# A change to a kernel

A Trainium2 kernel in raw Bass. Each change is traced through the code before it is run; then its result is given, and at the end why.

## The inputs

From the reference program:

~~~python
D_MODEL = 1024
BATCH = 1
SEQ = 512
DEPTH = 1
MEM_TOKENS = 256
D_FF = 2816
NORM_EPS = 1e-6
GDN_HEADS = 4
GDN_HEAD_DIM = 128
GDN_WIDTH = GDN_HEADS * GDN_HEAD_DIM
GDN_CONV = 4
GDN_CHUNK = 64
MOBA_HEADS = 4
MOBA_HEAD_DIM = 64
MOBA_WIDTH = MOBA_HEADS * MOBA_HEAD_DIM
MOBA_BLOCK = 256
MOBA_TOPK = 3
MOBA_Q_BLOCK = 128
MEM_HEADS = 4
MEM_HEAD_DIM = 64
MEM_WIDTH = MEM_HEADS * MEM_HEAD_DIM
D_MIX = GDN_WIDTH + MOBA_WIDTH + MEM_WIDTH
IN_SPLITS = (GDN_WIDTH, GDN_WIDTH, GDN_WIDTH, GDN_WIDTH, GDN_HEADS, GDN_HEADS,
             MOBA_WIDTH, MOBA_WIDTH, MOBA_WIDTH, MEM_WIDTH)
kernel_name = "hymba_gdn_moba_macaron_layer"
_drawn_inputs = setup_inputs
def setup_inputs(seed: int = 0) -> dict:
    key = jax.random.key(seed)
    ks = jax.random.split(key, 24)
    f32 = jnp.float32
    L = DEPTH
    d_in = sum(IN_SPLITS)
    def dense(k, fan_in, fan_out):
        return jax.random.normal(k, (L, fan_in, fan_out), f32) * fan_in ** -0.5
    def gain(k, n):
        return 1.0 + 0.02 * jax.random.normal(k, (L, n), f32)
    dt = jnp.exp(jax.random.uniform(ks[8], (L, GDN_HEADS), f32, math.log(1e-3), math.log(1e-1)))
    return {
        "x": jax.random.normal(ks[0], (BATCH, SEQ, D_MODEL), f32),
        "mem": jax.random.normal(ks[1], (BATCH, MEM_TOKENS, D_MODEL), f32),
        "ffn1_norm": gain(ks[2], D_MODEL),
        "ffn1_w_gate": dense(ks[3], D_MODEL, D_FF),
        "ffn1_w_up": dense(ks[4], D_MODEL, D_FF),
        "ffn1_w_down": dense(ks[5], D_FF, D_MODEL),
        "mix_norm": gain(ks[6], D_MODEL),
        "w_in": dense(ks[7], D_MODEL, d_in),
        "gdn_conv_w": jax.random.normal(ks[9], (L, GDN_CONV, 3 * GDN_WIDTH), f32) * GDN_CONV ** -0.5,
        "gdn_a_log": jnp.log(jax.random.uniform(ks[10], (L, GDN_HEADS), f32, 1.0, 16.0)),
        "gdn_dt_bias": dt + jnp.log(-jnp.expm1(-dt)),
        "gdn_out_norm": gain(ks[11], GDN_HEAD_DIM),
        "moba_q_norm": gain(ks[12], MOBA_HEAD_DIM),
        "moba_k_norm": gain(ks[13], MOBA_HEAD_DIM),
        "mem_norm": gain(ks[14], D_MODEL),
        "w_mem_kv": dense(ks[15], D_MODEL, 2 * MEM_WIDTH),
        "mem_q_norm": gain(ks[16], MEM_HEAD_DIM),
        "mem_k_norm": gain(ks[17], MEM_HEAD_DIM),
        "w_out": dense(ks[18], D_MIX, D_MODEL),
        "ffn2_norm": gain(ks[19], D_MODEL),
        "ffn2_w_gate": dense(ks[20], D_MODEL, D_FF),
        "ffn2_w_up": dense(ks[21], D_MODEL, D_FF),
        "ffn2_w_down": dense(ks[22], D_FF, D_MODEL),
    }
def setup_inputs(seed=0):
    import zlib
    import numpy as np
    out = dict(_drawn_inputs(seed))
    spreads = {}
    factors = {'ffn1_norm': 5.773,
     'mix_norm': 4.022,
     'gdn_out_norm': 20.352,
     'moba_q_norm': 196.241,
     'moba_k_norm': 144.86,
     'mem_norm': 32.981,
     'mem_q_norm': 27.458,
     'mem_k_norm': 33.616,
     'ffn2_norm': 34.517}
    for name, (base, spread) in spreads.items():
        noise = np.random.default_rng([zlib.crc32(name.encode()), seed]).standard_normal(out[name].shape)
        drawn = base * np.exp(spread * noise) if base else spread * noise
        out[name] = __import__('jax').numpy.asarray(drawn.astype(out[name].dtype))
    for name, factor in factors.items():
        out[name] = (out[name] * factor).astype(out[name].dtype)
    return out
~~~

## The kernel

This version passes the check below. Parts that the changes do not touch are left out, as marked.

~~~python
from contextlib import ExitStack
import concourse.bass as bass
from concourse import mybir
F32 = mybir.dt.float32
F32R = mybir.dt.float32r
ALU = mybir.AluOpType
ACT = mybir.ActivationFunctionType
AX = mybir.AxisListType
P = 128
T = 512
NC_ = T // P
D = 1024
KD = D // P
M = 256
MC = M // P
FG = 2816 // 256
H = 4
DH = 64
EPS = 1e-6
SCALE = DH ** -0.5
LEVELS = 7
# ... lines 22 to 28 stand in the diff
U_OUT = U_IN + 12
UNITS = U_FFN[1] + 3 * FG
RAW = 2
RING = 3
EARLY = 4
C_ID, C_UP, C_ONE, C_NEG, C_LEV = 0, P, 2 * P, 3 * P, 4 * P
C_IDC = C_LEV + (LEVELS - 1) * DH
C_REL = C_IDC + DH
C_SEL = C_REL + T
C_N = C_SEL + 2
S_G1, S_GM, S_G2, S_GMEM = 0, KD, 2 * KD, 3 * KD
S_CONV = 4 * KD
S_OG = S_CONV + 12 * 4
S_MQ, S_MK, S_CQ, S_CK = S_OG + 1, S_OG + 2, S_OG + 3, S_OG + 4
S_ALOG = S_OG + 5
S_DT = S_ALOG + H
S_N = S_DT + H
def build(nc, stream, x_in, mem_in, ab_in, small_in, const_in, out):
    with ExitStack() as ctx:
        arena_bytes = 208 * 1024
        arena = ctx.enter_context(nc.sbuf_tensor("arena", [P, (arena_bytes - 600) // 4], F32))
        base = (nc.sbuf_base - arena_bytes + 600 + 255) // 256 * 256
        cursor = [base]
        def place(name, shape, dt=F32, at=None):
            size = 4
            for n in shape[1:]:
                size *= n
            if at is None:
                at = cursor[0]
                cursor[0] += (size + 31) // 32 * 32
            return nc.alloc_sbuf_tensor_at(name, shape, dt, offset=at), at, at + (size + 31) // 32 * 32
        def sem(name):
            return ctx.enter_context(nc.semaphore(name))
        x, _, _ = place("x", [P, KD, T])
        ahi, a_hi0, _ = place("ahi", [P, KD, T], F32R)
        alo, a_lo0, _ = place("alo", [P, KD, T], F32R)
        raw, _, _ = place("raw", [P, RAW, 2048])
        whi, whi_at, _ = place("whi", [P, RING, 2048], F32R)
        wlo, wlo_at, _ = place("wlo", [P, RING, 2048], F32R)
        rbc, _, _ = place("rbc", [P, T])
        cst, _, _ = place("cst", [P, C_N])
        small, _, _ = place("small", [P, S_N])
        rtm, _, _ = place("rtm", [P, 3, NC_])
        rmem, _, _ = place("rmem", [P, 2, MC])
        msq_, _, _ = place("stat_mean", [P, 48])
        root, _, _ = place("stat_root", [P, 48])
        newt, _, _ = place("stat_newton", [P, 48])
        inv0, _, _ = place("stat_inv", [P, 48])
        rqk, _, _ = place("rqk", [P, 8, NC_])
        ratt, _, _ = place("ratt", [P, 6, NC_, 2])
        rmk, _, _ = place("rmk", [P, MC, H])
        gain_qk, _, _ = place("gain_qk", [P, 2])
        gates, _, _ = place("gates", [P, 16, 16])
        rowmax, _, _ = place("rowmax", [P, 4])
        negmax, _, _ = place("negmax", [P, 4])
        rowsum, _, _ = place("rowsum", [P, 4])
        rowinv, _, _ = place("rowinv", [P, 4])
        cursor[0] = (cursor[0] + 255) // 256 * 256
        mid = cursor[0]
        qkv, _, _ = place("qkv", [P, 12, T])
        z, z_at, _ = place("z", [P, H, T])
        mq, _, _ = place("mq", [P, 2, T])
        mk, _, _ = place("mk", [P, 2, T])
        cq, cq_at, _ = place("cq", [P, 2, T])
        mv, _, _ = place("mv", [P, NC_, M])
        ck, _, _ = place("ck", [P, 2, M])
        cv, _, _ = place("cv", [P, MC, M])
        kt, kt_at, _ = place("kt", [P, NC_, H, P])
        pt, pt_at, _ = place("pt", [P, NC_, H, P])
        xt, xt_at, _ = place("xt", [P, NC_, H, P])
        dec, dec_at, _ = place("dec", [P, H, P])
        at_, at_at, _ = place("at", [P, 2, H, P])
        abr, _, _ = place("abr", [P, MV], at=dec_at)
        abhi, _, nxt = place("abhi", [P, MV], F32R, at=at_at)
        ablo, _, _ = place("ablo", [P, MV], F32R, at=nxt)
        _, spare, _ = place("spare", [P, T])
        top = cursor[0]
        assert top <= base + arena_bytes - 600, (top, base + arena_bytes)
        cin, _, nxt = place("cin", [P, 2, T + 4], at=kt_at)
        sqk, _, _ = place("sqk", [P, 4, T], at=xt_at)
        sqa, _, _ = place("sqa", [P, 4, T], at=z_at)
# ... lines 110 to 117 left out
        mem_ptr, _, _ = place("mem_ptr", [P, 2, MC, P], at=xt_at + two)
# ... lines 119 to 121 left out
        rsb, _, nxt = place("rsb", [P, H, P], at=a_lo0)
        vsb, _, nxt = place("vsb", [P, H, P], at=nxt)
        state, _, _ = place("state", [P, 2, H, P], at=nxt)
        gbuf, _, nxt = place("gbuf", [P, 2, T], at=mid)
        hhi, _, nxt = place("hhi", [P, 4, T], F32R, at=nxt)
        hlo, _, nxt2 = place("hlo", [P, 4, T], F32R, at=nxt)
        sqx, _, _ = place("sqx", [P, KD, T], at=z_at)
        memx, _, nxt = place("memx", [P, KD, M], at=kt_at)
        memhi, _, nxt = place("memhi", [P, KD, M], F32R, at=nxt)
        memlo, _, nxt = place("memlo", [P, KD, M], F32R, at=nxt)
        memsq, _, _ = place("memsq", [P, KD, M], at=cq_at)
        warm, _, _ = place("warm", [P, T], F32R, at=mid)
        msum, _, nxt2 = place("msum", [P, M], at=nxt2)
        mksq, _, nxt2 = place("mksq", [P, 2, M], at=nxt2)
        ck_rows, _, _ = place("ck_rows", [P, MC, M], at=spare)
        assert nxt2 <= z_at
        ahi2, _, _ = place("ahi2", [P, KD, T], F32R, at=kt_at)
        alo2, _, _ = place("alo2", [P, KD, T], F32R, at=z_at)
        sqx2, _, nxt2 = place("sqx2", [P, KD, T], at=mid + 2 * T * 4)
        sum2_hi, sum2_lo, ones_r = (place(f"sum2_{i}", [P, T], F32R, at=nxt2 - (KD - i) * T * 4)[0] for i in (1, 2, 7))
        x_hi, x_lo, x_sq = (ahi, ahi, ahi2), (alo, alo, alo2), (sqx, sqx, sqx2)
        assert nxt <= top
        psum = [ctx.enter_context(nc.psum_tensor(f"bank{i}", [P, T], F32)) for i in range(8)]
# ... lines 145 to 151 left out
        def heads(bank):
            return psum[bank][:, :].rearrange("p (h t) -> p h t", h=H)
        def pairs_of(bank):
            return psum[bank][:, :].rearrange("p (j h t) -> p j h t", j=2, h=H)
# ... lines 156 to 164 left out
        def step(bank):
            return psum[bank][:, M:T].rearrange("p (j q t) -> p j q t", j=2, q=2)
# ... lines 167 to 232 left out
        def wslice(parts, u, k, c0, n, width):
            s = u % RING
            return parts[:, s, k * width + c0:k * width + c0 + n]
# ... lines 236 to 246 left out
        SCORE_BANKS, TURN_BANKS = (2, 3), (7, 0)
# ... lines 248 to 257 left out
        def _(sp):
            def part(u, c0, c1, done):
                sp.dma_start(raw[:, u % RAW, c0:c1], stream[u:u + 1, :, c0:c1].rearrange("o p n -> (o p) n")
                             ).then_inc(done, 16)
            sp.dma_start(small[:], small_in).then_inc(small_sem, 16)
            for i in range(NP):
                k0, k1 = PIECES[i], PIECES[i + 1]
# ... lines 265 to 290 left out
        def _(pool):
# ... lines 292 to 294 left out
            def split(u, count):
                pool.wait_ge(w_hi, count + 1)
                nc.gpsimd.tensor_tensor(wlo[:, u % RING, :], raw[:, u % RAW, :],
                                        whi[:, u % RING, :].bitcast(F32), ALU.subtract).then_inc(w_lo, 1)
# ... lines 299 to 305 left out
            def masks(pair, l):
# ... lines 307 to 310 left out
                elif l == 1:
# ... lines 312 to 341 left out
        def _(act):
            A = nc.scalar
            def weight_hi(u, count=None, loads=None):
# ... lines 345 to 349 left out
                A.activation(whi[:, u % RING, :], raw[:, u % RAW, :], ACT.Copy).then_inc(w_hi, 1)
# ... lines 351 to 360 left out
            def part_hi(u, c0, c1, landed, count, done):
                act.wait_ge(landed, count)
                A.activation(whi[:, u % RING, c0:c1], raw[:, u % RAW, c0:c1], ACT.Copy).then_inc(done, 1)
# ... lines 364 to 367 left out
            for i in range(NP):
                k0, k1 = PIECES[i], PIECES[i + 1]
# ... lines 370 to 442 left out
            for n in range(6):
# ... lines 444 to 448 left out
                for q in (2 * n, 2 * n + 1):
# ... lines 450 to 453 left out
                    elif q == 5:
                        qk_row_copy(0)
                    elif q == 7:
                        for t in (5, 6, 7, 4):
                            qk_square(t)
                    elif q == 9:
# ... lines 460 to 529 left out
            def result(p):
                c, t = divmod(p, 2)
                act.wait_ge(pv_done, NM + p + 1)
                A.activation(ahi[:, 4 + t, c * P:(c + 1) * P], psum[TURN_BANKS[0]][:, 0:P], ACT.Copy).then_inc(yb_hi, 1)
            def mem_result(t):
                act.wait_ge(ym_ready, NM)
                A.activation(ahi[:, 6 + t, :], cq[:, t, :], ACT.Copy).then_inc(ym_hi, 1)
# ... lines 537 to 682 left out
            for h in range(H):
# ... lines 684 to 686 left out
                A.activation(ahi[:, h, :], qkv[:, 8 + h, :], ACT.Copy).then_inc(y_hi, 1)
# ... lines 688 to 697 left out
        def _(dve):
# ... lines 699 to 707 left out
            def rsqrt(n, width, dst, done, c0=0):
# ... lines 709 to 714 left out
                V.scalar_tensor_tensor(out=dst, in0=t, scalar=1.5, in1=i0, op0=ALU.add,
                                       op1=ALU.mult).then_inc(done, 1)
# ... lines 717 to 721 left out
            def sum_tiles(sq, done):
                link(V.tensor_tensor(sq[:, 0:4, :], sq[:, 0:4, :], sq[:, 4:8, :], ALU.add))
                link(V.tensor_tensor(sq[:, 0:2, :], sq[:, 0:2, :], sq[:, 2:4, :], ALU.add))
                V.tensor_tensor(sq[:, 0, :], sq[:, 0, :], sq[:, 1, :], ALU.add).then_inc(done, 1)
# ... lines 726 to 765 left out
            def part_lo(u, c0, c1, split, count, done):
                dve.wait_ge(split, count)
                V.tensor_tensor(wlo[:, u % RING, c0:c1], raw[:, u % RAW, c0:c1],
                                whi[:, u % RING, c0:c1].bitcast(F32), ALU.subtract).then_inc(done, 1)
# ... lines 770 to 775 left out
            for i in range(NP):
                k0, k1 = PIECES[i], PIECES[i + 1]
# ... lines 778 to 1067 left out
            def result_low(p):
                c, t = divmod(p, 2)
                dve.wait_ge(yb_hi, p + 1)
                V.tensor_tensor(alo[:, 4 + t, c * P:(c + 1) * P], psum[TURN_BANKS[0]][:, 0:P],
                                ahi[:, 4 + t, c * P:(c + 1) * P].bitcast(F32), ALU.subtract).then_inc(yb_lo, 1)
            def mem_low_part(t):
                dve.wait_ge(ym_hi, t + 1)
                V.tensor_tensor(alo[:, 6 + t, :], cq[:, t, :], ahi[:, 6 + t, :].bitcast(F32),
# ... lines 1076 to 1242 left out
            for h in range(H):
# ... lines 1244 to 1248 left out
                if h >= 1:
                    dve.wait_ge(y_hi, h)
                    V.tensor_tensor(alo[:, h - 1, :], qkv[:, 7 + h, :], ahi[:, h - 1, :].bitcast(F32),
                                    ALU.subtract).then_inc(y_lo, 1)
            dve.wait_ge(y_hi, H)
            V.tensor_tensor(alo[:, H - 1, :], qkv[:, 11, :], ahi[:, H - 1, :].bitcast(F32),
# ... lines 1255 to 1266 left out
        def _(pe):
# ... lines 1268 to 1277 left out
            def wparts(u, k, c0, n, width):
                return wslice(whi, u, k, c0, n, width), wslice(wlo, u, k, c0, n, width)
            def x_stats(stage):
                pe.wait_ge(sum_ready, stage + 1)
                for c in range(NC_):
                    i = E.matmul(psum[STAT_BANKS[stage][0]][:, c:c + 1], x_sq[stage][:, 0, c * P:(c + 1) * P], ones[:, 0:1],
                                 start=True, stop=True)
                    if c == 0 and stage > 0:
                        i.then_inc(w_used, 1)
                i.then_inc(stat_done, 1)
            def x_sums(stage):
                pe.wait_ge(sum_ready, stage + 1)
                for e in range(2):
                    i = E.matmul(psum[STAT_BANKS[stage][0]][:], ones_r[:, 0:P],
                                 (sum2_hi, sum2_lo)[e][:], start=(e == 0),
                                 stop=(e == 1))
                i.then_inc(stat_done, 1)
            def spread(bank, c0, column):
                return E.matmul(psum[bank][:, c0:c0 + P], column, ident, start=True, stop=True)
            def spread_pair(bank, c0, two, used=False):
                for e in range(2):
                    i = E.matmul(psum[bank][e * DH:(e + 1) * DH, c0:c0 + P], two[:, e:e + 1].broadcast_to([P, DH]),
                                 ident, start=True, stop=True)
                    if used and e == 0:
                        i.then_inc(w_used, 1)
                return i
            def x_spread(stage):
                pe.wait_ge(rtm_ready, stage + 1)
                for c in range(NC_):
                    i = spread(STAT_BANKS[stage][1], c * P, rtm[:, stage, c:c + 1].broadcast_to([P, P]))
                i.then_inc(rbc_ps, 1)
            def mem_keys_values():
                for k in range(KD):
                    if k % 4 == 0:
                        pe.wait_ge(piece_lo, NP + 1 + k // 4)
                    if k == 2:
                        x_spread(0)
                    if k % 4 == 2:
                        pe.wait_ge(w_lo, U_MEM + 1 + k // 4)
                    pe.wait_ge(mem_lo, k + 1)
                    for c in range(MC):
                        i = split_product(psum[4 + c][:], wparts(U_MEM + k // 4, k % 4, 0, 2 * M, 2 * M),
                                          (memhi[:, k, c * P:(c + 1) * P], memlo[:, k, c * P:(c + 1) * P]),
                                          k, KD - 1, flip=True, used=c == 0 and k % 4 == 0)
                        if k == KD - 1:
                            i.then_inc(ck_ps, 1)
            def mem_stats():
                pe.wait_ge(mem_sum, 1)
                for c in range(MC):
                    i = E.matmul(psum[7][:, c:c + 1], msum[:, c * P:(c + 1) * P], ones[:, 0:1], start=True, stop=True)
                i.then_inc(mem_stat, 1)
            def ck_turn():
                pe.wait_ge(rmk_ready, 2)
                pe.wait_ge(r_ready, 2)
                for j in range(2):
                    for c in range(MC):
                        i = E.transpose(psum[CK_BANK][:, j * M + c * P:j * M + (c + 1) * P],
                                        ck_rows[:, c, j * P:(j + 1) * P], ident)
                i.then_inc(ckbc_ps, 1)
            def up_tile(u, a, bank, done, free=None, used=False, stage=0):
                if free is not None:
                    pe.wait_ge(*free)
                for k in range(KD):
                    i = split_product(psum[bank][:], wparts(u, k, a * P, P, 256),
                                      (x_hi[stage][:, k, :], x_lo[stage][:, k, :]), k, KD - 1, used=used and k == 0)
                return i.then_inc(done, 1)
            def down(u, b, free, last=False):
                for d in range(KD):
                    if d >= 4 or last:
                        pe.wait_ge(x_added, free + (d - 3))
                    for k in range(2):
                        i = split_product(psum[4 + d % 4][:], wparts(u, k, d * P, P, D),
                                          (hhi[:, 2 * b + k, :], hlo[:, 2 * b + k, :]), k, 1,
                                          used=d == 0 and k == 0)
                    i.then_inc(down_done, 1)
            def first_pair(u, bank, done):
                for k in range(KD):
                    if u == U_FIRST:
                        pe.wait_ge(a_hi, k + 1)
                        if k in PIECES[:NP - 1]:
# ... lines 1358 to 1365 stand in the diff
                    for a in range(2):
                        i = split_product(psum[bank + a][:], wparts(u, k, a * P, P, 256),
                                          (ahi[:, k, :], alo[:, k, :]), k, KD - 1,
                                          used=u > U_FIRST and k == 0 and a == 0)
                        if k == KD - 1:
                            i.then_inc(done, 1)
            def ffn(f, stage):
# ... lines 1373 to 1379 stand in the diff
                    pe.wait_ge(cst_in, 32)
                    x_stats(0)
                    mem_keys_values()
                else:
                    pe.wait_ge(w_lo, u0 + 1)
                    for k in range(KD):
                        pe.wait_ge(a_lo, KD * stage + k + 1)
                        i = split_product(psum[0][:], wparts(u0, k, 0, P, 256),
                                          (x_hi[stage][:, k, :], x_lo[stage][:, k, :]), k, KD - 1,
                                          used=k == 0)
                    i.then_inc(gate_done, 1)
                    up_tile(u0, 1, 1, gate_done, stage=stage)
                    pe.wait_ge(w_lo, u0 + 2)
                    for k in range(KD):
                        if k == KD // 2:
                            x_sums(stage)
                        i = split_product(psum[2][:], wparts(u0 + 1, k, 0, P, 256),
                                          (x_hi[stage][:, k, :], x_lo[stage][:, k, :]), k, KD - 1,
                                          used=k == 0)
                    i.then_inc(up_done, 1)
                    up_tile(u0 + 1, 1, 3, up_done, stage=stage)
                with pe.Fori(0, FG // 2) as j:
                    for b in range(2):
                        v = u0 + 2 + 3 * b
                        pe.wait_ge(w_lo, 6 * j + (v + 1))
                        for a in range(2):
                            up_tile(v, a, a, gate_done, (gate_scaled, 4 * j + (n0 + 2 * b + a + 1)), a == 0, stage)
                        pe.wait_ge(w_lo, 6 * j + (v + 2))
                        for a in range(2):
                            up_tile(v + 1, a, 2 + a, up_done, (h_done, 4 * j + (n0 + 2 * b + a + 1)), a == 0,
                                    stage)
                        pe.wait_ge(w_lo, 6 * j + (v + 3))
                        pe.wait_ge(h_lo, 4 * j + (n0 + 2 * b + 2))
                        pe.wait_ge(gate_scaled, 4 * j + (n0 + 2 * b + 4))
                        if f == 0 and b == 0:
                            pe.wait_ge(ck_raw, 2)
                            pe.wait_ge(ck_sq, 2)
                            pe.wait_ge(cv_raw, MC)
                        down(v + 2, b, 2 * KD * j + (d0 + KD * b))
                pe.wait_ge(w_lo, u0 + 3 * FG)
                pe.wait_ge(h_lo, n0 + 2 * FG)
                down(u0 + 3 * FG - 1, 0, d0 + KD * (FG - 1), last=True)
            ffn(0, 0)
            def in_part(q, n, a, k0, k1):
                if k0 == 0 and n >= 6:
                    pe.wait_ge(w_lo, U_IN + n + 1)
                if k0 == 0 and q >= 4:
                    pe.wait_ge(p_evac, q - 3 if q < 12 else q - 1 if q < 24 else q)
                for k in range(k0, k1):
                    i = split_product(psum[in_bank(q)][:], wparts(U_IN + n, k, a * P, P, 256),
                                      (ahi[:, k, :], alo[:, k, :]), k, KD - 1, used=n >= 2 and a == 0 and k == 0)
                if k1 == KD:
                    i.then_inc(p_done, 1)
            def in_tile(q, n, a):
                in_part(q, n, a, 0, KD)
            def mv_part(c, k0, k1):
                q = 12 + c
                if k0 == 0:
                    pe.wait_ge(w_lo, U_IN + 7)
                    pe.wait_ge(ab_lo, 1)
                    pe.wait_ge(p_evac, q - 3 if c < 2 else q - 1)
                for k in range(k0, k1):
                    w = wparts(U_IN + 6, k, 0, MV, MV) if k < KD - 1 else (abhi[:], ablo[:])
                    i = split_product(psum[in_bank(q)][:, 0:MV], w,
                                      (ahi[:, k, c * P:(c + 1) * P], alo[:, k, c * P:(c + 1) * P]),
                                      k, KD - 1, flip=True, used=c == 0 and k == 0)
                if k1 == KD:
                    i.then_inc(p_done, 1)
            def att_stats(i):
                pe.wait_ge(sqa_ready, i + 1)
                if i in (0, 2):
                    pe.wait_ge(mean_ready, 5 + i // 2)
                for c in range(NC_):
                    m = 2 * (stat_row(i) * NC_ + c)
                    ins = E.matmul(psum[7][:, m:m + 2], sqa[:, i % 4, c * P:(c + 1) * P], headsel,
                                   start=True, stop=True)
                ins.then_inc(sqa_used, 1)
            def qk_sums(g):
                pe.wait_ge(sqk_ready, 4 * g + 4)
                for j in range(4):
# ... lines 1460 to 1470 left out
            for n in range(6):
                pe.wait_ge(w_lo, U_IN + n + 1)
                if n == 0:
                    for k in range(KD):
                        pe.wait_ge(a_lo, KD + k + 1)
                        i = split_product(psum[0][:], wparts(U_IN, k, 0, P, 256), (ahi[:, k, :], alo[:, k, :]),
# ... lines 1477 to 1481 left out
                    continue
# ... lines 1483 to 1508 left out
            def prep_decay(c):
# ... lines 1510 to 1512 left out
                elif c == 1:
                    pe.wait_ge(qe_ready, 1)
                elif c == 2:
# ... lines 1516 to 1524 left out
            def prep(c):
# ... lines 1526 to 1530 left out
                elif c == 2:
                    pe.wait_ge(y_sb, 3 * LAST)
                elif c == 3:
# ... lines 1534 to 1660 left out
            def turn(p, e):
# ... lines 1662 to 1666 left out
                elif e == 0:
                    pe.wait_ge(yb_lo, p)
                elif p == 4:
                    pe.wait_ge(o_sb, 4)
                elif p >= 5:
                    pe.wait_ge(pt_sb, n_turn(p))
                for b in range(n):
                    bank, m = (TURN_BANKS[0], e * n + b) if p < 4 else (TURN_BANKS[e], b)
                    i = E.transpose(psum[bank][:, m * P:(m + 1) * P], prob[a % 4][:, b * P:(b + 1) * P], ident)
# ... lines 1676 to 1721 left out
            def scan_o(c):
# ... lines 1723 to 1726 left out
                elif c == 2:
# ... lines 1728 to 1920 left out
            def out_terms(d, ks, used=0):
                for k in ks:
                    terms = split_product(psum[4 + d % 4][:], wparts(U_OUT + d // 2, k, (d % 2) * P, P, 256),
                                          (ahi[:, k, :], alo[:, k, :]), order.index(k), KD - 1,
# ... lines 1925 to 2025 left out
~~~

## The check

Each version is built for the chip and then run in the instruction-level simulator with its race detector on. The run must end, and the outputs must be finite and agree with the reference within bounds. A version can fail by a data race, a semaphore race, a deadlock, NaN or inf, wrong values, a read of memory that it has not written, or a refusal by the build. The simulator fills memory that was never written with NaN and refuses most reads of bytes that still belong to an earlier tile.

## Change 1, to the kernel above

~~~diff
--- before.py
+++ after.py
@@ -22,7 +22,7 @@
 SLOPES = [2.0 ** (-8.0 * (h + 1) / H) for h in range(H)]
 U_FFN = [2, 2 + 3 * FG + 12 + 4]
 U_FIRST, U_MEM = 0, 2
-PIECES = [0, 2, 4, 6, 8]
+PIECES = [0, 1, 2, 4, 6, 8]
 NP = len(PIECES) - 1
 U_IN = 2 + 3 * FG
 MV = 256 + 8
@@ -1358,8 +1358,19 @@
                             pe.wait_ge(piece_lo, PIECES.index(k) + 1)
                         if k == PIECES[NP - 1]:
                             pe.wait_ge(w_lo, 1)
+                        for a in range(2):
+                            E.matmul(psum[bank + a][:], wslice(whi, u, k, a * P, P, 256), ahi[:, k, :],
+                                     start=(k == 0), stop=False)
+                            E.matmul(psum[bank + a][:], wslice(wlo, u, k, a * P, P, 256), ahi[:, k, :],
+                                     start=False, stop=False)
                         pe.wait_ge(a_lo, k + 1)
-                    elif k == 0:
+                        for a in range(2):
+                            i = E.matmul(psum[bank + a][:], wslice(whi, u, k, a * P, P, 256), alo[:, k, :],
+                                         start=False, stop=(k == KD - 1))
+                            if k == KD - 1:
+                                i.then_inc(done, 1)
+                        continue
+                    if k == 0:
                         pe.wait_ge(piece_lo, NP)
                     elif k == 4:
                         pe.wait_ge(w_lo, 2)
@@ -1373,7 +1384,7 @@
                 n0, u0, d0 = 2 * FG * f, U_FFN[f], KD * FG * f
                 if f == 0:
                     pe.wait_ge(warm_ready, 1)
-                    for _ in range(28):
+                    for _ in range(19):
                         E.matmul(psum[7][:], warm[:, 0:P], warm[:], start=True, stop=True)
                     first_pair(U_FIRST, 0, gate_done)
                     first_pair(U_FIRST + 1, 2, up_done)
~~~

### Trace

**Step 1: the diff, hunk by hunk.**
- Hunk 1 changes `PIECES` from `[0, 2, 4, 6, 8]` to `[0, 1, 2, 4, 6, 8]`, so `NP` goes from 4 to 5. It touches the piece loops of `sp`, `act` and `dve`, and the counts on `piece_lo`.
- Hunk 2 (`first_pair`): for `u == U_FIRST`, `split_product` gives way to explicit matmuls. The `whi`×`ahi` and `wlo`×`ahi` products now come before `pe.wait_ge(a_lo, k + 1)`, and `whi`×`alo` comes after it. PSUM banks are `bank` and `bank + 1`, and `done` is `gate_done`. The old `elif k == 0` becomes `if k == 0`, behind a `continue`.
- Hunk 3 cuts the warm-up matmuls into bank 7 from 28 to 19.

**Step 2: the pieces as a partition of unit 0.** The pairs (k0, k1) are (0,1), (1,2), (2,4), (4,6), (6,8). A k tile of the unit is 256 columns, because `wslice` gives `k * 256 + c0`. The pieces are then columns 0:256, 256:512, 512:1024, 1024:1536 and 1536:2048, if the loops scale k by 256 (those lines are left out). They cover 2048 columns with no gap or overlap. Constants such as `U_IN` and `U_FFN` do not use `NP`, so the unit numbering stays.

**Step 3: PE waits on `piece_lo` within unit 0.** The test `k in PIECES[:NP - 1]` now uses `[0, 1, 2, 4]`.
- k=0 waits for 1, k=1 for 2, k=2 for 3, and k=3 rests on the third piece (2,4).
- k=4 waits for 4, and k=5 rests on the piece (4,6).
- k=6 equals `PIECES[4]` and waits `w_lo` ≥ 1, which also covers k=7.

Every `wlo` slice read therefore has a wait on its own piece, in the same form as before: 0, 2, 4 with counts 1, 2, 3, then 6 on `w_lo`.

**Step 4: does the larger `NP` shift the later counts consistently?** Four pieces of unit 0 use `piece_lo` and the fifth uses `w_lo`. Unit 1's first half then makes `piece_lo` 5, and `if k == 0: pe.wait_ge(piece_lo, NP)` asks for 5. Its second half is `w_lo` 2, awaited at k=4. The memory units ask for `NP + 1 + k // 4`, which is 6 at k=0 and 7 at k=4. With the old `NP` these were 4, 5 and 6 after three piece increments. The PE side has no stale literal. The producer calls inside the piece loops are left out; the printed heads `for i in range(NP)` in `sp`, `act` and `dve` all take the new length.

**Step 5: is a high half read too early?** A new matmul reads `whi` for k before `a_lo` is awaited. `part_lo` waits `dve.wait_ge(split, count)`, and only then reads `whi` and writes `wlo` with `.then_inc(done, 1)`. The semaphore that PE waits on thus follows the ACT write of `whi` transitively. The increments are attached to the engine instructions, and the Trainium skill's PSUM page says that such updates fire on completion. Both weight halves are covered without `a_lo`.

**Step 6: is `ahi[:, k, :]` ready without `a_lo`?** The line `pe.wait_ge(a_hi, k + 1)` stands at the top of each unit-0 trip, ahead of the new matmuls. For k=0 it asks for 1, for k=3 it asks for 4, and for k=7 it asks for 8. The low part is read only after `pe.wait_ge(a_lo, k + 1)`. The instructions that increment `a_hi` are in left-out lines. The wait is unchanged, so if its increments follow the tile writes in order, it orders this read by itself.

DVE may read `ahi` while PE reads it, to form `alo`. These two reads of SBUF do not race, and no printed line rewrites `ahi` in this phase.

**Step 7: PSUM groups.** At k=0, bank 0 gets `whi`·`ahi` with `start=True`, then `wlo`·`ahi` with `start=False`. Bank 1 gets the same pair. After the wait, each bank gets `whi`·`alo` with `start=False`.
- At k=3 all six matmuls have `start=False` and `stop=False`.
- At k=7 the last matmul of each bank has `stop=True` and is followed by `i.then_inc(done, 1)`.

Could starting bank 1 clear bank 0's bits? The PSUM page confines that clearing to the bank containing the output, so the interleaved groups stay independent. `gate_done` rises by 2, once per bank, each on that bank's final matmul. The old code also incremented inside the `a` loop at k=7. Both counts match.

**Step 8: values and operand shapes.** The stationary slice is 128 columns of F32R and the moving operand is `[P, 512]` F32R. The output is 512 fp32, which is one bank. The products are high·high, low·high and high·low, the usual three terms; `split_product`'s body is left out, so its exact terms cannot be compared. Its arguments were the same pairs of operands. The new sum carries every term down to the negligible low·low, so only rounding order can move.

**Step 9: `used` and the control flow.** For unit 0, `used=u > U_FIRST and ...` was false, so the explicit matmuls rightly carry no `w_used` increment. Unit 1 still reaches `split_product` with `used` true at k=0, a=0. The `continue` keeps unit 0 out of `if k == 0` and `elif k == 4`; for unit 1 the new `if` is the same test as the old `elif`. No increment is gained or lost.

**Step 10: can the earlier matmuls block anything?** They add no wait, and the same waits stand in the same order: `a_hi`, `piece_lo` or `w_lo`, then `a_lo`. If DVE makes `alo` before or after the next piece, both are still met before that point in the old program too. Finer pieces let k=1 need its own piece, which does not depend on PE because unit 0 fills free slots.

**Step 11: warm-up.** `warm_ready` is still awaited. The nineteen matmuls each have `start=True, stop=True` on bank 7, and nothing counts them. `warm` shares bytes with `gbuf` at `mid`. The first `gbuf` work follows `gate_done`, which comes after the warm-ups on PE, where matmuls complete in order. `mem_stats` later starts bank 7 afresh. The cut leaves no unwritten data.

**Step 12: new piece landings.** One more piece needs one more landing condition, which would be either its own semaphore or a higher count. The DMA page warns that transfers in flight on a shared semaphore can satisfy an earlier count. Those lines are left out, so no fault can be established; the loops and PE counts scale with `NP`.

**Step 13: weighing.** The riskiest new access is the read of `ahi[:, k, :]` ahead of `a_lo`. `pe.wait_ge(a_hi, k + 1)` closes it, and the `piece_lo`/`w_lo` waits close `whi` and `wlo`. The remaining doubt is a hidden literal for four pieces or a shared landing semaphore. The forecast is a pass.

Verdict before the run: it passes the check (chance of passing: 85 in 100).

### Result

The version passed the check.

## Why change 1 passed

A near version deadlocked:

~~~text
DeadlockException: Deadlock detected!
simulate(): machine quiescent with 7 timeline(s) still parked — deadlock:
  Core 0: DVE waits for PE, PE waits for DVE.
  The program has branches, so an instruction said to be still to come may never run.
  Core 0: DVE is stuck at I-1234 (RegisterAlu, just before kernel.py:826): gate_done (Sem154) is 3 and must be >= 4. PE I-2706 (Matmult, kernel.py:1274) adds 1 on each pass of its loop, and PE is stuck in that loop at I-2795; 9 more instructions would add to it.
[cut]
~~~

From that version to this one:

~~~diff
--- before.py
+++ after.py
@@ -1368,6 +1368,6 @@
                             i = E.matmul(psum[bank + a][:], wslice(whi, u, k, a * P, P, 256), alo[:, k, :],
                                          start=False, stop=(k == KD - 1))
-                        if k == KD - 1:
-                            i.then_inc(done, 1)
+                            if k == KD - 1:
+                                i.then_inc(done, 1)
                         continue
                     if k == 0:
~~~

The riskiest new accesses are the matmuls on `ahi[:, k, :]` and both weight halves ahead of `pe.wait_ge(a_lo, k + 1)`. They stay covered: `pe.wait_ge(a_hi, k + 1)` heads each unit-0 trip, and `piece_lo` or `w_lo` is awaited before them. `alo` is still read after `a_lo`. Each bank has one `start=True` matmul, at k=0, and the PSUM page limits its clearing to that bank.

The rewritten tail must also keep what `done` gains, 2 per call; it does so with one increment per bank. With `if k == KD - 1: i.then_inc(done, 1)` inside `for a in range(2)`, `first_pair(U_FIRST, 0, gate_done)` adds 2. In the near version that `if` stood after the loop, so only bank 1's last matmul signalled and the pair added 1. The message fits one missing increment: `gate_done` is 3 where DVE needs at least 4. The likely make-up is 1 from `first_pair` plus 2 from the first two gate tiles of the Fori loop. PE is parked in that loop, waiting for DVE. Its exact wait is not printed, but its gate tiles wait on `gate_scaled`, which is likely what DVE's progress feeds. The rule, that a completion semaphore must gain the total that is awaited, comes from the code and the message.

The trace in hindsight. The forecast was right. Step 7 decided the point that the near version broke: two increments of `gate_done`, one on each bank's final matmul. Steps 5 and 6 closed the early reads of weights and `ahi` with printed waits. Step 2 (column scaling), step 4 (producers of `piece_lo`), step 6 (producers of `a_hi`), step 8 (the body of `split_product`), step 10 (free slots, with no dependence on PE), step 11 (first `gbuf` work after `gate_done`) and step 12 (landing semaphores) rested on left-out lines or a guess. The pass settles for the simulator the doubts about a hidden literal for four pieces and about landing counts; it settles nothing about them on a chip, which is not run.

To carry over. When a helper call inside a per-bank loop is unrolled into split matmuls, check that the completion semaphore still gains the same total, with no increment ahead of the last matmul it stands for, and that each operand read moved ahead of a wait is covered by an earlier wait, directly or transitively.
